# A change to a kernel

A Trainium2 kernel in Tile. Each change is traced through the code before it is run; then its result is given, and at the end why.

## The inputs

From the reference program:

~~~python
D_MODEL = 2048
BATCH = 1
SEQ = 512
DEPTH = 1
D_HGRN = D_MODEL // 2
HGRN_HEAD_DIM = 128
HGRN_HEADS = D_HGRN // HGRN_HEAD_DIM
D_CONV = D_MODEL - D_HGRN
D_MIX = D_HGRN + D_CONV
CONV_WIDTH = 3
CHUNK = 64
D_FF = -(-8 * D_MODEL // (3 * 256)) * 256
EPS = 1e-6
SPLIT_SIZES = (D_HGRN, D_HGRN, D_HGRN, D_HGRN, D_HGRN, D_CONV, D_CONV, D_CONV)
D_IN_PROJ = sum(SPLIT_SIZES)
SPLIT_OFFSETS = [int(o) for o in np.cumsum(SPLIT_SIZES)[:-1]]
kernel_name = "bidir_hgrn2_shortconv_hybrid"
_drawn_inputs = setup_inputs
def setup_inputs(seed: int = 0) -> dict:
    key = jax.random.key(seed)
    ks = jax.random.split(key, 12)
    f32 = jnp.float32
    nrm = lambda k, shape, fan_in: jax.random.normal(k, shape, f32) * (fan_in ** -0.5)
    return {
        "x": jax.random.normal(ks[0], (BATCH, SEQ, D_MODEL), f32),
        "attn_norm_w": 1.0 + 0.02 * jax.random.normal(ks[1], (DEPTH, D_MODEL), f32),
        "w_in": nrm(ks[2], (DEPTH, D_MODEL, D_IN_PROJ), D_MODEL),
        "lb_fwd": 0.1 * jax.random.normal(ks[3], (DEPTH, D_HGRN), f32),
        "lb_bwd": 0.1 * jax.random.normal(ks[4], (DEPTH, D_HGRN), f32),
        "hgrn_norm_w": 1.0 + 0.02 * jax.random.normal(ks[5], (DEPTH, D_HGRN), f32),
        "conv_w": nrm(ks[6], (DEPTH, CONV_WIDTH, D_CONV), CONV_WIDTH),
        "w_out": nrm(ks[7], (DEPTH, D_MIX, D_MODEL), D_MIX),
        "ffn_norm_w": 1.0 + 0.02 * jax.random.normal(ks[8], (DEPTH, D_MODEL), f32),
        "w_gate_up": nrm(ks[9], (DEPTH, D_MODEL, 2 * D_FF), D_MODEL),
        "w_down": nrm(ks[10], (DEPTH, D_FF, D_MODEL), D_FF),
        "final_norm_w": 1.0 + 0.02 * jax.random.normal(ks[11], (D_MODEL,), f32),
    }
def setup_inputs(seed=0):
    import zlib
    import numpy as np
    out = dict(_drawn_inputs(seed))
    spreads = {}
    factors = {'hgrn_norm_w': 7.588, 'ffn_norm_w': 4.744, 'final_norm_w': 2.903}
    for name, (base, spread) in spreads.items():
        noise = np.random.default_rng([zlib.crc32(name.encode()), seed]).standard_normal(out[name].shape)
        drawn = base * np.exp(spread * noise) if base else spread * noise
        out[name] = __import__('jax').numpy.asarray(drawn.astype(out[name].dtype))
    for name, factor in factors.items():
        out[name] = (out[name] * factor).astype(out[name].dtype)
    return out
~~~

## The kernel

This version passes the check below. Parts that the changes do not touch are left out, as marked.

~~~python
import math
from contextlib import ExitStack
import concourse.bass as bass
import concourse.tile as tile
from concourse import mybir
F32 = mybir.dt.float32
F32R = mybir.dt.float32r
I32 = mybir.dt.int32
AF = mybir.ActivationFunctionType
ALU = mybir.AluOpType
PSUM = bass.MemoryType.PSUM
DRAM = bass.MemoryType.DRAM
P = 128
T = 512
DM = 2048
KT = DM // P
# ... lines 17 to 26 left out
CG = 3
DFF = 5632
FT = DFF // P
EPS = 1e-6
H = T // 2
QW = 8 * P
NJ = [8, 8, 6]
# ... lines 34 to 41 stand in the diff
def vap(t, off, dims):
    a = t[:]
    return bass.AP(a.tensor, a.offset + off, [list(a.ap[0])] + [list(d) for d in dims])
class K:
    def __init__(self, ctx, tc):
        self.tc, self.nc, self.ctx = tc, tc.nc, ctx
        self.n = 0
        self.const = self.pool(ctx, "const", 1)
        self.wp = self.pool(ctx, "wp", 3)
        self.dp = self.pool(ctx, "dp", 1, DRAM)
    def pool(self, ctx, name, bufs, space=None, **kw):
        if space is not None:
            kw["space"] = space
        return ctx.enter_context(self.tc.tile_pool(name=name, bufs=bufs, **kw))
    def nm(self, s):
        self.n += 1
        return f"{s}_{self.n}"
    def slot(self, dt=F32, pool=None):
        return (pool or self.tp).tile([P, T], dt, tag="s", name=self.nm("s"))
    def pair(self):
        return self.tp.tile([P, 2, 2, H], F32, tag="d", name=self.nm("d"), bufs=DPF)
    def bank(self, tag):
        return self.ps.tile([P, T], F32, tag=tag, name=self.nm(tag), bufs=self.banks[tag])
# ... lines 65 to 111 left out
    def sub(self, out, a, b):
        self.nc.vector.tensor_tensor(out=out, in0=a, in1=b, op=ALU.subtract)
    def add(self, out, a, b):
        self.nc.vector.tensor_tensor(out=out, in0=a, in1=b, op=ALU.add)
    def mul(self, out, a, b):
        self.nc.vector.tensor_tensor(out=out, in0=a, in1=b, op=ALU.mult)
    def split(self, hi, lo, src):
        self.nc.scalar.copy(hi, src)
        self.sub(lo, src, hi.bitcast(F32))
    def split_scaled(self, hi, lo, src, w):
        self.nc.scalar.activation(hi, src, AF.Copy, scale=w)
        self.nc.vector.scalar_tensor_tensor(out=lo, in0=src, scalar=w, in1=hi.bitcast(F32),
                                            op0=ALU.mult, op1=ALU.subtract)
    def hl(self, src, w=None, pool=None):
        pool = pool or self.sp
        hi, lo = self.slot(F32R, pool), self.slot(F32R, pool)
        if w is None:
            self.split(hi, lo, src)
        else:
            self.split_scaled(hi, lo, src, w)
        return hi, lo
    def load(self, dram, n=DM, pieces=1):
        raw = self.wp.tile([P, DM], F32, tag="raw", name=self.nm("raw"), bufs=RAWB)
        c = n // pieces
        for i in range(pieces):
            s = slice(i * c, (i + 1) * c)
            self.nc.sync.dma_start(out=raw[:, s], in_=dram[:, s])
        return raw
    def wsplit(self, src, n=QW, pieces=1):
        hi = self.wp.tile([P, QW], F32R, tag="hi", name=self.nm("hi"), bufs=HLB)
        lo = self.wp.tile([P, QW], F32R, tag="lo", name=self.nm("lo"), bufs=HLB)
        c = n // pieces
        for i in range(pieces):
            s = slice(i * c, (i + 1) * c)
            self.split(hi[:, s], lo[:, s], src[:, s])
        return hi, lo
    def weights(self, dram, n=DM, pieces=1):
        raw = self.load(dram, n, pieces)
        p = max(1, pieces * QW // n)
        return [self.wsplit(raw[:, c:min(c + QW, n)], min(QW, n - c), p) for c in range(0, n, QW)]
    def mm3(self, out, ahi, alo, bhi, blo, start, stop, **kw):
        mm = self.nc.tensor.matmul
        mm(out, ahi, bhi, start=start, stop=False, **kw)
        mm(out, ahi, blo, start=False, stop=False, **kw)
        mm(out, alo, bhi, start=False, stop=stop, **kw)
# ... lines 157 to 163 stand in the diff
            if tick:
                tick()
        return ps
    def rstd_steps(self, sq, n, tn=T, plus=None, keep=None, over=None, fill=lambda n: None):
        nc = self.nc
        g = tn // P
        ps = self.bank("m")
        sqs = sq if isinstance(sq, list) else [sq]
        for i in range(g):
            for m, s in enumerate(sqs):
                nc.tensor.matmul(ps[:, i:i + 1], s[:, i * P:(i + 1) * P], self.ones[:, 0:1],
                                 start=m == 0, stop=m == len(sqs) - 1)
        ms = self.const.tile([P, 4], F32, tag="rs_ms", name=self.nm("ms"), bufs=2)
        fill(3)
        if keep is not None:
            nc.vector.tensor_copy(out=keep, in_=ps[:, :g])
        if plus is not None:
            self.add(ms, ps[:, :g], plus)
        nc.vector.tensor_scalar(out=ms[:, :g], in0=ps[:, :g] if plus is None else ms,
                                scalar1=1.0 / n, scalar2=EPS, op0=ALU.mult, op1=ALU.add)
        rc = self.const.tile([P, 4], F32, tag="rs_rc", name=self.nm("rc"), bufs=2)
        nc.gpsimd.tensor_tensor(out=rc[:, :g], in0=ms[:, :g], in1=self.mhalf[:, :g], op=ALU.pow)
        if over is not None:
            nc.vector.reciprocal(out=ms[:, :g], in_=over[:, :g])
            self.mul(rc[:, :g], rc[:, :g], ms[:, :g])
        fill(2)
        diag = self.slot()
        nc.vector.tensor_tensor(
            out=vap(diag, 0, [[P, g], [1, P]]), in0=vap(self.ident, 0, [[0, g], [1, P]]),
            in1=vap(rc, 0, [[1, g], [0, P]]), op=ALU.mult)
# ... lines 194 to 197 left out
    def stationary(self, Kt, B):
        kc = self.slot()
        self.nc.scalar.copy(vap(kc, 0, [[2 * B, T // (2 * B)], [B, 2], [1, B]]),
                            vap(Kt, 0, [[2 * B, T // (2 * B)], [T + B, 2], [1, B]]))
        return kc
    def recurrence(self, q, Kt, T1, V, res):
        nc = self.nc
        rp = self.rp
# ... lines 206 to 223 left out
        for lb in range(9):
            B = 1 << lb
            if B < P:
                ps = self.bank("r")
# ... lines 228 to 231 left out
            elif B == P:
                ps = self.bank("r")
                for g in range(4):
                    d = g % 2
                    t = g ^ 1
                    nc.tensor.matmul(ps[:, g * P:(g + 1) * P], Kt[:, d, g * P:(g + 1) * P],
                                     Qt[:, 1 - d, t * P:(t + 1) * P], start=True, stop=True)
            else:
                for d in range(2):
                    ps = self.bank("r")
                    tq = 256 * (1 - d)
                    for j in range(2):
                        s = 2 * d + j
                        nc.tensor.matmul(ps[:, j * 256:(j + 1) * 256],
                                         Kt[:, d, s * P:(s + 1) * P],
                                         Qt[:, 1 - d, tq:tq + 256], start=True, stop=True)
                    nc.scalar.copy(A[:, 2 * d:2 * d + 2, tq:tq + 256],
                                   vap(ps, 0, [[256, 2], [1, 256]]))
                break
            np_ = T // (2 * B)
            kap = vap(Kt, 0, [[T + B, 2], [2 * B, np_], [1, B]])
            self.mul(kap, kap, vap(Tl, 1, [[n - 1, 2], [2, np_], [0, B]]))
            if 2 * B < P:
                kc = self.stationary(Kt, 2 * B)
            qb = vap(Qt, 0, [[2 * B, np_], [1, B]])
            self.mul(qb, qb, vap(Tl, n + 1, [[2, np_], [0, B]]))
            qf = vap(Qt, T + B, [[2 * B, np_], [1, B]])
            self.mul(qf, qf, vap(Tl, 0, [[2, np_], [0, B]]))
            if B < P:
                Tn = rp.tile([P, 2, n // 2], F32, tag=f"T{n // 2}", name=self.nm("T"))
                self.mul(Tn, vap(Tl, 0, [[n, 2], [2, n // 2]]), vap(Tl, 1, [[n, 2], [2, n // 2]]))
                Tl, n = Tn, n // 2
                nc.vector.copy_predicated(Ad, vap(self.masks, lb * P, [[0, 4], [1, P]]),
                                          vap(ps, 0, [[P, 4], [1, P]]))
            else:
                nc.scalar.copy(vap(A, P, [[1280, 2], [384, 2], [1, P]]),
                               vap(ps, 0, [[256, 2], [128, 2], [1, P]]))
# ... lines 269 to 271 left out
        for s in range(4):
            nc.tensor.matmul(po, V(s), A[:, s, :], start=(s == 0), stop=(s == 3))
        res.append(po)
def body(tc, xT, small, wi, wp, wo, wg, wd, out):
# ... lines 276 to 284 stand in the diff
        fd = k.dp.tile([4, 8, P, T], F32, name="fd")
        md = k.dp.tile([KT, P, T], F32, name="md")
        gd = k.dp.tile([NH, P, T], F32, name="gd")
        zd = k.dp.tile([3, P, T], F32, name="zd")
# ... lines 289 to 291 left out
        E = mybir.EngineType
        by_hand = {E.PE, E.DVE, E.Activation}
        k.R = k.slot(pool=k.sp)
        k.rk = k.const.tile([P, 4], F32, name="rk")
# ... lines 296 to 302 stand in the diff
        h = heads(k, ctx, hT, ws, zs, wi, wp, gd, qd, vd, md)
        with tc.manual_schedule(engines=by_hand):
# ... lines 305 to 313 stand in the diff
    nc = k.nc
    col = lambda i: k.sm[:, i:i + 1]
    neg = k.const.tile([P, 8], F32, name="neg")
    nc.vector.tensor_scalar_mul(out=neg, in0=k.sm[:, C_ATT + 8:C_ATT + 16], scalar1=-1.0)
    hT, F = {}, {}
    order = [j + 4 * i for i in (0, 2, 1, 3) for j in range(4)]
    def forms(j, xa, xb):
        w = col(C_ATT + 8 + j)
        stt = nc.vector.scalar_tensor_tensor
        b11, b12, b21, b22 = xa[:, :H], xa[:, H:], xb[:, :H], xb[:, H:]
        nc.scalar.activation(xa, xa, AF.Copy, scale=col(C_ATT + j))
        yield
        k.sub(b11, b12, b11)
        stt(out=b22, in0=b22, scalar=neg[:, j:j + 1], in1=b11, op0=ALU.mult, op1=ALU.add)
        stt(out=b21, in0=b21, scalar=w, in1=b22, op0=ALU.mult, op1=ALU.add)
        yield
        todo = []
# ... lines 331 to 337 stand in the diff
            k.sub(*t)
    later = []
    def work(n):
        for _ in range(n):
            if later:
                if next(later[0], "end") == "end":
                    later.pop(0)
    raw = [[k.wp.tile([P, DM], F32, tag="raw", name=k.nm("raw"), bufs=RAWB) for _ in range(2)]
           for _ in range(2)]
    pss = [[k.bank(t) for t in "gggg"], [k.bank(t) for t in "rrrm"]]
    xs = {}
    for n, kt in enumerate(order):
        x = xs[kt] = k.slot(pool=k.hp if kt % 8 < 6 else None)
        nc.sync.dma_start(out=x, in_=xT[kt])
        if kt % 2 == 0:
            j = kt // 2
            s = slice((j % 4) * T, (j % 4 + 1) * T)
            d = slice((j % 2) * T, (j % 2 + 1) * T)
            for i in range(2):
                nc.sync.dma_start(out=raw[i][j // 4][:, s], in_=wi[i, j // 4, :, s])
# ... lines 358 to 364 stand in the diff
        sq = k.slot() if n else k.ssum
        nc.scalar.activation(sq, x, AF.Square)
        if n > 1:
            k.add(k.ssum, k.ssum, before)
        before = sq
        work(WORK)
        e = slice((kt % 4) * 256, (kt % 4 + 1) * 256)
        for i in range(2):
            for t in range(4):
                s = slice(t * P, (t + 1) * P)
                k.mm3(pss[i][t][:, :256], hT[kt][0][:, s], hT[kt][1][:, s], w[i][0][:, e],
                      w[i][1][:, e], n == 0, n == KT - 1)
        if kt >= 8:
            later.append(forms(kt - 8, xs[kt - 8], xs[kt]))
    k.add(k.ssum, k.ssum, before)
    ws = k.weights(wp[0])
    held = []
    for i in range(2):
        for t in range(4):
# ... lines 384 to 387 left out
                nc.vector.tensor_copy(out=h, in_=pss[i][t][:, :256])
            else:
                nc.scalar.copy(h, pss[i][t][:, :256])
            held.append(h)
# ... lines 392 to 398 stand in the diff
    def rows():
        rc, pb = next(rs)
        nc.scalar.copy(k.R, pb)
        nc.vector.tensor_copy(out=k.rk, in_=rc)
        for n, h in enumerate(held):
            nc.scalar.activation(h, h, AF.Copy, scale=k.rk[:, n % 4:n % 4 + 1])
            nc.sync.dma_start(out=vd[n], in_=h)
    def store(i):
        z = k.slot()
# ... lines 408 to 413 stand in the diff
            ticks[10] = lambda: next(rs)
        if i == 1:
            ticks[2] = rows
            ticks[5] = lambda: store(0)
        if i < 2:
            ticks[3] = lambda: ws.extend(k.weights(wp[i + 1]))
        else:
            b12 = load_b12(k, xT)
            ticks[2] = lambda: store(1)
            for j in range(8):
# ... lines 424 to 433 stand in the diff
            yield
# ... lines 435 to 443 stand in the diff
    got = []
    for j in range(0, 8, 2):
        x = k.slot()
        k.nc.sync.dma_start(out=vap(x, 0, [[H, 2], [1, H]]),
# ... lines 448 to 457 left out
def stream(k, hT, F, rest, xT, wp, gd, qd, md, zd):
# ... lines 459 to 464 left out
    def silu(z, out):
# ... lines 466 to 468 left out
        k.mul(z, z, s)
        nc.sync.dma_start(out=out, in_=z)
    def taps(j, h):
        k.mul(u[j], u[j], h)
        yield
        y[j] = h
        yield from conv(k, j, u.pop(j), h)
    def gated(j, b):
        m = y.pop(j)
        k.mul(m, m, b)
# ... lines 479 to 487 left out
    make = []
    def unit(rows, done):
        kind = Proj if len(make) < 3 * CG + 2 + QS // 2 else LastProj
        make.append((lambda n=len(make): kind(k, [wp[r] for r in rows], F, n > 1),
                     lambda unit, p: unit.post(p, done)))
    for h in range(1, QS, 2):
        unit([3 * h, 3 * h + 3], lambda i, z, h=h: later.append(silu(z, qd[h + i])))
    for c in range(CG):
        js = 2 * c, 2 * c + 1
        unit([33 + 3 * j for j in js], lambda i, z, js=js: u.update({js[i]: z}))
        unit([34 + 3 * j for j in js], lambda i, z, js=js: later.append(taps(js[i], z)))
        unit([32 + 3 * j for j in js], lambda i, z, js=js: later.append(gated(js[i], z)))
        for g in [(0,), (1,), (2, 3)][c]:
            unit([24 + 2 * g + i for i in range(2)],
                 lambda i, z, g=g: later.append(silu(z, gd[2 * g + i])))
    s = Stream(k, make, [len(make) - 2], len(make) - 2)
    ws = []
    end = s.steps.index((len(make) - 1, 7))
    for i in s.run(L):
        for _ in range(2):
# ... lines 508 to 510 left out
        if later and i != end + 1:
            if next(later[0], "end") == "end":
                later.pop(0)
        if i == end - B12:
            b12 = load_b12(k, xT)
        if i == end + 1:
            for j in range(8):
                k.split_scaled(hT[j][0][:, H:], hT[j][1][:, H:], b12[j],
                               k.sm[:, C_ATT + j:C_ATT + j + 1])
            zs = []
            for n in range(3):
                zs.append(k.slot(pool=None if n else k.sp))
                nc.sync.dma_start(out=zs[n], in_=zd[n])
        if i in (len(s.steps) - 4, len(s.steps) - 2):
            if not ws:
                raw = k.load(wp[33 + 6 * CG])
            c = (1 - len(ws)) * QW
            ws.insert(0, k.wsplit(raw[:, c:c + QW]))
    while later:
        if next(later[0], "end") == "end":
            later.pop(0)
    return ws, zs
# ... lines 533 to 539 stand in the diff
    act = [(kt, hT[kt]) for kt in [*range(8, KT), *range(8)]]
    pending = []
    extra = []
    count = []
    def tick():
        if pending and next(pending[0], "end") == "end":
            pending.pop(0)
    def segment():
        done, n, lead = count
        count[0] += 1
        part = lambda i: PARTS * max(0, i - lead) // (n - lead)
        for _ in range(part(done + 1) - part(done)):
            tick()
        if extra and done % EXTRA == 0 and next(extra[0], "end") == "end":
            extra.pop(0)
    def values_mm(w):
        two = [k.bank("g") for _ in range(2)]
        outs = [two[t // 2][:, (t % 2) * 256:(t % 2 + 1) * 256] for t in range(4)]
        for i, (kt, t) in enumerate((kt, t) for t in range(4) for kt in range(KT)):
            hi, lo = w[kt // 4]
            e = slice((kt % 4) * 256, (kt % 4 + 1) * 256)
            s = slice(t * P, (t + 1) * P)
            k.mm3(outs[t], hT[kt][0][:, s], hT[kt][1][:, s], hi[:, e], lo[:, e],
                  kt == 0, kt == KT - 1)
# ... lines 564 to 566 left out
    def values(srcs):
        vs = []
        for t, src in enumerate(srcs):
            v = k.rp.tile([P, 256], F32, tag="v", name=k.nm("v"), bufs=8)
            nc.scalar.activation(v, src, AF.Copy, scale=rk[:, t:t + 1])
            vs.append(v)
# ... lines 573 to 575 left out
    def evac(ps, pool=None):
        z = k.slot(pool=pool)
        k.mul(z, ps, R)
# ... lines 579 to 584 left out
    mhl = []
    order = [*range(7), *range(8, 8 + 2 * CG), 7, *range(8 + 2 * CG, KT)]
    def again():
        i = order[len(mhl)]
        if i in mixed:
            m = mixed[i]
        else:
            m = k.slot()
            nc.gpsimd.dma_start(out=m, in_=md[i])
        mhl.append((i, k.hl(m, pool=k.hp if len(mhl) < 9 else None)))
    def keep_steps(i, m):
        sq = k.slot()
        nc.scalar.activation(sq, m, AF.Square)
        yield
        k.add(ssum, ssum, sq)
        if i in order[-2:]:
            mixed[i] = m
        else:
            nc.sync.dma_start(out=md[i], in_=m)
    def keep(i, m):
        for _ in keep_steps(i, m):
            pass
    def head_rest(h, q, Kt, T1):
# ... lines 608 to 613 left out
        nc.scalar.copy(o, res[0])
# ... lines 615 to 620 left out
        k.mul(o, o, r[1])
        nc.vector.scalar_tensor_tensor(out=o, in0=o, scalar=col(C_HN + h), in1=g,
                                       op0=ALU.mult, op1=ALU.mult)
        keep(h, o)
    V = {}
    def v(i):
        if i < 2:
            V[i] = []
            for t in range(4):
                V[i].append(k.rp.tile([P, 256], F32, tag="v", name=k.nm("v"), bufs=8))
# ... lines 631 to 634 left out
    def q(h):
        if 1 <= h <= QS:
            z = Q[h] = k.slot(pool=k.sp)
# ... lines 638 to 660 left out
    def c(i):
        j = i // 3 + 2 * CG
        last = j == NCV - 1
        z = C[i % 3] = proj(32 + 3 * j + (i + 1) % 3, k.sp if i % 3 == 0 else None)
        if i % 3 == 1:
            extra.append(conv_rest(j, C[0], z, last))
        elif i % 3 == 2 and last:
            while extra:
                for _ in extra.pop(0):
                    pass
    def conv_rest(j, u, h, last):
        k.mul(u, u, h)
        yield
        y = k.slot(pool=k.sp if last else None)
# ... lines 675 to 678 left out
        k.mul(y, y, C.pop(2))
# ... lines 680 to 693 left out
    for n, window in enumerate(windows):
# ... lines 695 to 699 left out
                                                     [[P, P], [P * P, 7], [1, P]]))
            k.masks = masks
            yield
        if n == 8:
# ... lines 704 to 710 stand in the diff
        again()
    yield mhl
def out_proj(k, xT, mhl, wo, x1d, fd):
    nc = k.nc
    F = {}
    spilled = ["t1", "t2", "b22", "t3"]
    def form(name, j, src):
        p = [p for p in FORMS if FORMS[p] == name][0]
        if p in PLAIN[0]:
            nc.sync.dma_start(out=fd[spilled.index(name), j, :, :H], in_=src)
            return
        f = k.slot(F32R, k.sp)
        k.split(f[:, :H], f[:, H:], src)
# ... lines 724 to 730 stand in the diff
    total = None
    for i in range(KT):
        j = i // 2
        e = j + 8 * (i % 2)
        ws = k.weights(wo[e])
        xs = k.slot()
        nc.sync.dma_start(out=xs, in_=xT[e])
        ps = k.gemm(ws, mhl)
        x1 = k.slot()
        k.add(x1, ps, xs)
        nc.sync.dma_start(out=x1d[e], in_=x1)
        if i == 0:
# ... lines 743 to 749 stand in the diff
            k.add(total, total, xs)
        x = k.slot()
        nc.vector.scalar_tensor_tensor(out=x, in0=x1, scalar=k.sm[:, C_FFN + e:C_FFN + e + 1],
                                       in1=S, op0=ALU.mult, op1=ALU.mult)
        X[i % 2] = x
        if i % 2:
            b11, b12 = X[0][:, :H], X[0][:, H:]
            b21, b22 = X[1][:, :H], X[1][:, H:]
            form("b11", j, b11)
            form("b21", j, b21)
            form("b22", j, b22)
            k.sub(b11, b12, b11)
            form("t1", j, b11)
            k.sub(b12, b22, b12)
            form("t3", j, b12)
            k.sub(b22, b11, b22)
            form("t2", j, b22)
            k.add(b21, b21, b22)
            form("t4", j, b21)
    return F, k.rstd_steps(total, DM, over=rc)
ORDER = (1, 2, 4, 5, 6, 3, 7)
FORMS = {1: "b11", 2: "b21", 4: "t4", 5: "t1", 6: "t2", 3: "b22", 7: "t3"}
class Unit:
    def __init__(self, k, rows, F, dma=False, nj=8):
        self.k, self.rows, self.F, self.dma, self.nj = k, rows, F, dma, nj
    def load(self, row):
        n = self.nj * P
# ... lines 777 to 783 left out
    def sum(self, out, a):
        pool = self.k.nc.gpsimd
        if self.dma:
            pool.dma_start(out=out, in_=a, accum_op=ALU.add)
# ... lines 788 to 801 left out
    def wsplit(self, p):
        k, n = self.k, self.nj * P
        self.sums(p)
        src = getattr(self, {1: "a11", 2: "a12", 4: "a22", 5: "a21", 6: "a11", 3: "a12", 7: "a22"}[p])
        hi = k.wp.tile([P, QW], F32R, tag="hi", name=k.nm("hi"), bufs=HLB)[:, :n]
        k.nc.scalar.copy(hi, src)
        yield
        lo = k.wp.tile([P, QW], F32R, tag="lo", name=k.nm("lo"), bufs=HLB)[:, :n]
        k.sub(lo, src, hi.bitcast(F32))
        yield hi, lo
    def product(self, p, w):
# ... lines 813 to 818 left out
        ps = getattr(self, bank)
        for j in range(self.nj):
            s = slice(j * P, (j + 1) * P)
            bh, bl = self.F[FORMS[p], j][:2]
            k.mm3(ps[:, :H], w[0][:, s], w[1][:, s], bh, bl, start and j == 0,
                  stop and j == self.nj - 1, skip_group_check=True)
    def post(self, p):
        k = self.k
        copy = k.nc.scalar.copy
        if p == 1:
            self.g, self.v = k.slot(), k.slot()
        g, v = self.g, self.v
        if p == 1:
            copy(g[:, :H], self.b[:, :H])
        elif p == 2:
            k.add(g[:, :H], g[:, :H], self.a[:, :H])
        elif p == 5:
            copy(v[:, :H], self.d[:, :H])
        elif p == 6:
            copy(g[:, H:], self.b[:, :H])
        elif p == 3:
            k.add(g[:, H:], g[:, H:], self.d[:, :H])
            self.s = k.slot()
        elif p == 7:
            copy(v[:, H:], self.b[:, :H])
    def lower(self):
        k, s, v = self.k, self.s, self.v
# ... lines 846 to 862 stand in the diff
        mm = k.nc.tensor.matmul
        bank = {1: "b", 2: "a", 3: "d", 4: "e", 5: "d", 6: "b", 7: "b"}[p]
        start, stop = p in (1, 2, 4, 5), p in (2, 3, 4, 7)
        if start:
            setattr(self, bank, k.bank("g" if bank in "bd" else "r"))
# ... lines 868 to 876 stand in the diff
        copy = k.nc.scalar.copy
        two = lambda ps: vap(ps, 0, [[H, 2], [1, H]])
        if p == 1:
            self.G = k.pair()
            copy(self.G[:, 0], two(self.b))
        elif p == 2:
            k.add(self.G[:, 0], self.G[:, 0], two(self.a))
        elif p == 5:
            self.W = k.pair()
            copy(self.W[:, 1], two(self.d))
        elif p == 6:
            copy(self.G[:, 1], two(self.b))
        elif p == 3:
            G = self.G
# ... lines 891 to 901 stand in the diff
        k, g = self.k, self.g
        if p == 3:
            k.mul(g, g, rho)
            k.nc.scalar.activation(self.s, g, AF.Sigmoid)
        elif p == 7:
            k.mul(g, g, rho)
# ... lines 908 to 919 stand in the diff
        copy = k.nc.scalar.copy
        if p == 1:
            self.v = k.slot()[:, :H]
            copy(y[0][:, :H], self.b[:, :H])
        elif p == 2:
            k.add(y[0][:, :H], y[0][:, :H], self.a[:, :H])
        elif p == 4:
            k.add(y[1][:, :H], x[1][:, :H], self.e[:, :H])
        elif p == 5:
            copy(self.v, self.d[:, :H])
        elif p == 6:
            copy(y[0][:, H:], self.b[:, :H])
            k.add(self.v, self.v, x[1][:, H:])
        elif p == 3:
            k.add(y[0][:, H:], y[0][:, H:], self.d[:, :H])
            k.add(y[0], y[0], x[0])
            done(y[0], slice(0, T))
        elif p == 7:
            k.add(y[1][:, H:], self.v, self.b[:, :H])
            k.add(y[1][:, :H], y[1][:, :H], self.b[:, :H])
            done(y[1], slice(0, T))
class Final(Last):
    order = (1, 2, 4, 6, 7, 5, 3)
    def sums(self, p):
        k = self.k
        if p == 4:
            k.sub(self.a11, self.a11, self.a21)
        elif p == 6:
            self.sum(self.a12, self.a11)
            k.add(self.a22, self.a22, self.a11)
    def post(self, p, x, y, done):
        k = self.k
        copy = k.nc.scalar.copy
        lo, hi = slice(0, H), slice(H, T)
        if p == 1:
            copy(y[0][:, lo], self.b[:, :H])
            k.add(x[0][:, lo], x[0][:, lo], y[0][:, lo])
        elif p == 2:
            k.add(y[0][:, lo], x[0][:, lo], self.a[:, :H])
            done(y[0], lo)
        elif p == 4:
            k.add(x[1][:, lo], x[1][:, lo], self.e[:, :H])
        elif p == 6:
            k.add(x[0][:, hi], x[0][:, hi], self.b[:, :H])
        elif p == 7:
            k.add(y[1][:, lo], x[1][:, lo], self.b[:, :H])
            done(y[1], lo)
            k.add(x[1][:, hi], x[1][:, hi], self.b[:, :H])
        elif p == 5:
            k.add(y[1][:, hi], x[1][:, hi], self.d[:, :H])
            done(y[1], hi)
        elif p == 3:
            k.add(y[0][:, hi], x[0][:, hi], self.d[:, :H])
            done(y[0], hi)
class LastProj(Proj):
# ... lines 975 to 995 stand in the diff
        self.units, self.splits, self.ws = {}, {}, {}
        steps = self.steps = []
        rest = []
        n = 0
        while n < len(make):
# ... lines 1001 to 1013 left out
    def load(self, n, row):
        if row == 0:
            self.units[n] = self.make[n][0]()
        self.units[n].load(row)
    def wsplit(self, i):
        if 0 < i <= len(self.steps):
            n, p = self.steps[i - 1]
            self.ws[i - 1] = next(self.splits.pop(i - 1))
            if p in (3, 7) and n < len(self.make) - 2:
# ... lines 1023 to 1029 left out
    def post(self, i):
        n, p = self.steps[i]
        self.make[n][1](self.units[n], p)
    def run(self, L):
        for i in range(L):
            self.wsplit(i)
        for i, (n, p) in enumerate(self.steps):
# ... lines 1037 to 1042 left out
def ffn(k, F, fd, rsteps, wg, wd, hfd, x1d, out):
# ... lines 1044 to 1048 left out
    rho = []
    def form(b, j, name, src, op=None, *ab):
# ... lines 1051 to 1053 left out
        if list(FORMS)[i] in PLAIN[1 + b]:
# ... lines 1055 to 1061 left out
    def forms(b, j, h0, h1):
        b11, b12, b21, b22 = h0[:, :H], h0[:, H:], h1[:, :H], h1[:, H:]
        before = None
# ... lines 1065 to 1074 left out
    def done(n):
        def put(g):
            if n % 2 == 0:
                first.append(g)
            else:
                later.append(forms(n // 16, (n % 16) // 2, first.pop(), g))
        return put
# ... lines 1082 to 1085 left out
    def square(t, e, c):
# ... lines 1087 to 1096 left out
        else:
            sums.append(sq)
    def finish(c, end):
# ... lines 1100 to 1102 left out
        _, pb = next(rs)
        if not end:
            R = k.slot()[:, :H]
            nc.scalar.copy(R, pb[:, :H])
        yield
        for d in range(8):
            o = k.slot(pool=k.sp)
            for i in range(2):
                e = d + 8 * i
                r = pb[:, :H] if end else R
                half = o[:, i * H:(i + 1) * H]
                if e in gained:
                    k.mul(half, y[d][i][:, c], r)
# ... lines 1116 to 1118 left out
                if i:
                    (nc.scalar if d % 2 else nc.sync).dma_start(
                        out=bass.AP(out.tensor, out.offset + d * P * T + c.start,
                                    [[T, P], [8 * P * T, 2], [1, H]]),
                        in_=vap(o, 0, [[H, 2], [1, H]]))
                yield
    def fill(n):
        for _ in range(n):
# ... lines 1127 to 1129 left out
    F = [F, {}, {}, {}]
    make = []
    for n in range(FT):
        f = order[n]
        make.append((lambda f=f, n=n: GateUp(k, (wg[f], wg[FT + f]), F[0], n > 3),
                     lambda u, p, n=n: u.post(p, rho[0] if rho else None, done(n))))
# ... lines 1136 to 1142 stand in the diff
        kind = Last if d < 6 else Final
        make.append((lambda d=d, kind=kind: kind(k, (wd[d, :, c], wd[d + 8, :, c]), F[3], d > 1, NJ[2]),
                     lambda u, p, d=d: u.post(p, x[d], y[d], lambda t, c: later.append(
                             square(t, d + 8 * (t is y[d][1]), c)))))
    ends = [FT - 1, FT + 7, FT + 15]
    zipped = [0] + [n for e in ends for n in (e - 1, e + 1)] + [len(make) - 2]
# ... lines 1149 to 1155 stand in the diff
                nc.sync.dma_start(out=x[d][i], in_=x1d[d + 8 * i])
    s = Stream(k, make, zipped, len(make) - 2, begin)
    steps = s.steps
    def work():
        if later:
            if next(later[0], "end") == "end":
                later.pop(0)
    wait = []
    plain = []
    halves = []
# ... lines 1166 to 1172 stand in the diff
                nc.sync.dma_start(out=f[:, H:].bitcast(F32), in_=src[:, :H])
# ... lines 1174 to 1180 stand in the diff
            k.sub(f[:, H:], f[:, H:].bitcast(F32), f[:, :H].bitcast(F32))
        while plain and plain[0][0] <= i and len(halves) < PRATE:
            f = plain.pop(0)[1]
            nc.scalar.copy(f[:, :H], f[:, H:].bitcast(F32))
            halves.append(f)
# ... lines 1186 to 1188 left out
    for i in s.run(L):
        n, p = steps[i]
        if i:
            while wait and wait[0][0] < i:
                reload(*wait.pop(0)[1:], i - 1)
# ... lines 1194 to 1196 left out
        if i == len(steps) - 3:
            while later:
                work()
            f = finish(slice(0, H), False)
            next(f)
            fin.append(f)
        elif i > len(steps) - 3:
            while later:
                work()
            late.append(i)
            fill(FILLS[len(late) - 1])
        if i == 2:
# ... lines 1209 to 1215 stand in the diff
    while later:
        work()
    end = finish(slice(H, T), True)
    next(end)
    fill(FILLS[2])
    next(end)
    fill(KT)
    for _ in end:
        pass
    assert not wait
def layout(x, attn_norm_w, w_in, lb_fwd, lb_bwd, hgrn_norm_w, conv_w, w_out, ffn_norm_w,
# ... lines 1227 to 1235 left out
    win = w_in.reshape(KT, P, 64, P)
    order = [t for h in range(NH) for t in (h, 8 + h, 16 + h)] + [*range(32, 40)]
    order += [t for j in range(NCV) for t in (40 + j, 48 + j, 56 + j)]
    wp = win[:, :, order, :].transpose(2, 1, 0, 3).reshape(56, P, DM)
    wi = w_in[:, 3072:4096].reshape(2, 8, P, 4, 256).transpose(3, 0, 2, 1, 4).reshape(4, 2, P, DM)
    return {
        "xT": c(x[0].T).reshape(KT, P, T),
# ... lines 1243 to 1245 left out
        "wo": c(w_out.reshape(KT, P, KT, P).transpose(2, 1, 0, 3).reshape(KT, P, DM)),
        "wg": c(wgu.reshape(KT, P, 2 * FT, P).transpose(2, 1, 0, 3).reshape(2 * FT, P, DM)),
        "wd": c(wdn.reshape(FT, P, KT, P).transpose(2, 1, 0, 3).reshape(KT, P, DFF)),
    }
def kernel(**inputs):
# ... lines 1251 to 1256 left out
    args = [nc.dram_tensor(n, a.shape, mybir.dt.from_np(a.dtype), kind="ExternalInput").ap()
            for n, a in arrays.items()]
    args.append(nc.dram_tensor("outT", (KT, P, T), F32, kind="ExternalOutput").ap())
# ... lines 1260 to 1264 left out
~~~

## The check

Each version is built for the chip and then run in the instruction-level simulator with its race detector on. The run must end, and the outputs must be finite and agree with the reference within bounds. A version can fail by a data race, a semaphore race, a deadlock, NaN or inf, wrong values, a read of memory that it has not written, or a refusal by the build. The simulator fills memory that was never written with NaN and refuses most reads of bytes that still belong to an earlier tile. Tile gives a tile its slot at its first write; tiles of one tag take their slots in the order in which the code first writes them, while other ready work may be reordered; a deadlock over slots is found when the kernel is built.

## Change 1, to the kernel above

~~~diff
--- before.py
+++ after.py
@@ -34,8 +34,7 @@
 PDELAY, PRATE = 4, 4
 PLAIN = [(), (1, 2, 4), (), ()]
 RAWB, HLB = 4, 5
-SPN, TPN, HPN = 39, 9, 19
-TPF, DPF = 8, 4
+SPN, S7N, TPN, DPF, HPN = 32, 7, 8, 4, 19
 RING = 2048
 C_ATT, C_LBF, C_LBB, C_HN, C_CV, C_FFN, C_FIN = 0, 16, 24, 32, 40, 64, 80
 NSM = 96
@@ -157,7 +156,7 @@
     def gemm(self, ws, act, tick=None):
         ps = self.bank("g")
         n = len(act)
-        for i, (k, (ah, al)) in enumerate(act):
+        for i, (k, (ah, al, *_)) in enumerate(act):
             hi, lo = ws[k // 8]
             s = slice((k % 8) * P, (k % 8 + 1) * P)
             self.mm3(ps, hi[:, s], lo[:, s], ah, al, i == 0, i == n - 1)
@@ -276,9 +275,10 @@
     with ExitStack() as ctx:
         k = K(ctx, tc)
         k.constants(small)
-        k.sp = k.pool(ctx, "sp", SPN)
-        tctx = ctx.enter_context(ExitStack())
-        k.tp = k.pool(tctx, "tp", TPN, side="right")
+        k.s7 = k.sp = k.pool(ctx, "s7", S7N)
+        k.tp = k.pool(ctx, "tp", TPN)
+        xctx = ctx.enter_context(ExitStack())
+        k.xp = k.pool(xctx, "xp", KT)
         k.ps = k.pool(ctx, "ps", 1, PSUM)
         k.banks = {"g": 4, "r": 3, "m": 1}
         x1d = k.dp.tile([KT, P, T], F32, name="x1d")
@@ -296,7 +296,7 @@
         k.xsum = k.const.tile([P, 4], F32, name="xsum")
         k.ssum = k.slot(pool=k.sp)
         with ExitStack() as hctx:
-            k.hp = k.pool(hctx, "hp0", HPN)
+            k.hp = k.pool(hctx, "hp0", HPN, side="right")
             with tc.manual_schedule(engines=by_hand):
                 hT, F, rest = start(k, xT, wi, wp, vd, zd)
                 ws, zs = stream(k, hT, F, rest, xT, wp, gd, qd, md, zd)
@@ -305,9 +305,9 @@
             next(h)
         with tc.manual_schedule(engines={E.PE}):
             mhl, = h
+        xctx.close()
+        k.sp = k.pool(xctx, "sp", SPN, reuse_waits="tile")
         forms, rho = out_proj(k, xT, mhl, wo, x1d, fd)
-        tctx.close()
-        k.tp = k.pool(tctx, "tf", TPF, side="right", reuse_waits="tile")
         with tc.manual_schedule(engines=by_hand):
             ffn(k, forms, fd, rho, wg, wd, hfd, x1d, out)
 def start(k, xT, wi, wp, vd, zd):
@@ -331,7 +331,7 @@
         for i, (name, src) in enumerate((("t1", b11), ("t2", b22), ("t4", b21))):
             f = k.slot(F32R, k.sp if 3 * j + i < 5 else k.hp)
             nc.scalar.copy(f[:, :H], src)
-            F[name, j] = f[:, :H], f[:, H:]
+            F[name, j] = f[:, :H], f[:, H:], vap(f, 0, [[H, 2], [1, H]])
             todo.append((f[:, H:], src, f[:, :H].bitcast(F32)))
         yield
         for t in todo:
@@ -358,7 +358,9 @@
         if kt % 4 == 0:
             w = [[k.wp.tile([P, QW], F32R, tag=t, name=k.nm(t), bufs=HLB) for t in ("hi", "lo")]
                  for _ in range(2)]
-        hT[kt] = k.hl(x, col(C_ATT + kt))
+        t = k.xp.tile([P, 2, T], F32R, tag="x", name=k.nm("x"))
+        hT[kt] = t[:, 0], t[:, 1], t
+        k.split_scaled(t[:, 0], t[:, 1], x, col(C_ATT + kt))
         if kt % 2 == 0:
             for i in range(2):
                 k.split(w[i][0][:, d], w[i][1][:, d], raw[i][j // 4][:, s])
@@ -392,7 +394,7 @@
     act = [(kt, hT[kt]) for kt in range(KT)]
     rs = k.rstd_steps(k.ssum, DM, keep=k.xsum)
     def t3(j, x):
-        h, l = [a[:, H:].bitcast(F32) for a in hT[j + 8]]
+        h, l = [a[:, H:].bitcast(F32) for a in hT[j + 8][:2]]
         nc.vector.scalar_tensor_tensor(out=x, in0=x, scalar=col(C_ATT + j), in1=h,
                                        op0=ALU.mult, op1=ALU.subtract)
         k.sub(x, l, x)
@@ -408,6 +410,7 @@
         k.mul(z, zs[i], k.R)
         nc.sync.dma_start(out=zd[i], in_=z)
     zs = []
+    lo, hi = slice(0, H), slice(H, T)
     for i in range(3):
         ticks = [lambda: work(WORK2)] * KT
         if i == 0:
@@ -424,10 +427,8 @@
                 ticks[8 + j] = lambda j=j: t3(j, b12[j])
         zs.append(k.gemm([ws.pop(0) for _ in range(2)], act, tick=lambda: ticks.pop(0)()))
     for j in range(8):
-        F["b11", j] = [a[:, :H] for a in hT[j]]
-        F["b21", j] = [a[:, :H] for a in hT[j + 8]]
-        F["b22", j] = [a[:, H:] for a in hT[j + 8]]
-        F["t3", j] = [a[:, H:] for a in hT[j]]
+        for name, kt, c in (("b11", j, lo), ("b21", j + 8, lo), ("b22", j + 8, hi), ("t3", j, hi)):
+            F[name, j] = *[a[:, c] for a in hT[kt][:2]], hT[kt][2][:, :, c]
     def rest():
         while later:
             work(1)
@@ -435,9 +436,9 @@
         store(2)
         yield
         for j in range(8):
-            hi, lo = F["t3", j]
-            nc.scalar.copy(hi, b12[j])
-            k.sub(lo, b12[j], hi.bitcast(F32))
+            h, l, _ = F["t3", j]
+            nc.scalar.copy(h, b12[j])
+            k.sub(l, b12[j], h.bitcast(F32))
             yield
     return hT, F, rest()
 def load_b12(k, xT):
@@ -533,7 +534,7 @@
 def heads(k, ctx, hT, w0, z0, wi, wp, gd, qd, vd, md):
     nc = k.nc
     rctx = ExitStack()
-    k.rp = k.pool(rctx, "rp", 1, reuse_waits="tile")
+    k.rp = k.pool(rctx, "rp", 1, side="right", reuse_waits="tile")
     masks = k.rp.tile([P, 7, P], I32, name="masks")
     col = lambda i: k.sm[:, i:i + 1]
     R, rk, ssum = k.R, k.rk, k.ssum
@@ -704,7 +705,7 @@
             while pending:
                 tick()
             rctx.close()
-            k.hp = k.pool(ctx, "hp", HPN, reuse_waits="tile")
+            k.hp = k.pool(ctx, "hp", HPN, side="right", reuse_waits="tile")
             for _ in range(9):
                 again()
     while len(mhl) < KT:
@@ -724,7 +725,7 @@
         if name in spilled:
             nc.sync.dma_start(out=fd[spilled.index(name), j], in_=f.bitcast(F32))
         else:
-            F[name, j] = (f[:, :H], f[:, H:], f)
+            F[name, j] = (f[:, :H], f[:, H:], vap(f, 0, [[H, 2], [1, H]]))
     steps = k.rstd_steps(k.ssum, DM, plus=k.xsum)
     next(steps)
     X = {}
@@ -743,7 +744,7 @@
             total = k.slot()
             nc.scalar.activation(total, x1, AF.Square)
             rc, pb = next(steps)
-            S = k.slot(pool=k.sp)
+            S = k.slot(pool=k.s7)
             nc.scalar.copy(S, pb)
         else:
             nc.scalar.activation(xs, x1, AF.Square)
@@ -846,17 +847,6 @@
         k.add(s[:, H:], v[:, H:], v[:, :H])
         k.add(s[:, :H], v[:, H:], self.e[:, :H])
         return s
-class Proj(Unit):
-    def post(self, p, done):
-        super().post(p)
-        k = self.k
-        if p == 3:
-            k.mul(self.g, self.g, k.R)
-            done(0, self.g)
-        elif p == 7:
-            s = self.lower()
-            k.mul(s, s, k.R)
-            done(1, s)
 class Wide(Unit):
     def product(self, p, w):
         k = self.k
@@ -868,9 +858,10 @@
         ps = getattr(self, bank)
         for j in range(self.nj):
             s = slice(j * P, (j + 1) * P)
-            f = self.F[FORMS[p], j][2]
-            mm(ps, w[0][:, s], f, start=start and j == 0, stop=False, skip_group_check=True)
-            mm(ps[:, H:], w[1][:, s], f[:, :H], start=False, stop=stop and j == self.nj - 1,
+            bh, _, f = self.F[FORMS[p], j]
+            mm(vap(ps, 0, [[H, 2], [1, H]]), w[0][:, s], f, start=start and j == 0, stop=False,
+               skip_group_check=True)
+            mm(ps[:, H:], w[1][:, s], bh, start=False, stop=stop and j == self.nj - 1,
                skip_group_check=True)
     def post(self, p):
         k = self.k
@@ -891,11 +882,24 @@
             k.add(G[:, 1], G[:, 1], two(self.d))
             k.add(G[:, :, 0], G[:, :, 0], G[:, :, 1])
         elif p == 7:
-            W = self.W
-            copy(W[:, 0], two(self.b))
-            k.add(W[:, 1], W[:, 1], W[:, 0])
-            k.add(W[:, 0], W[:, 0], two(self.e))
-            k.add(W[:, :, 0], W[:, :, 0], W[:, :, 1])
+            copy(self.W[:, 0], two(self.b))
+            self.lower()
+    def lower(self):
+        k, W = self.k, self.W
+        k.add(W[:, 1], W[:, 1], W[:, 0])
+        k.add(W[:, 0], W[:, 0], vap(self.e, 0, [[H, 2], [1, H]]))
+        k.add(W[:, :, 0], W[:, :, 0], W[:, :, 1])
+class Proj(Wide):
+    def post(self, p, done):
+        super().post(p)
+        if p in (3, 7):
+            self.scaled(p // 7, done)
+    def scaled(self, i, done):
+        k = self.k
+        z = k.slot()
+        two = lambda t: vap(t, 0, [[H, 2], [1, H]])
+        k.mul(two(z), (self.G, self.W)[i][:, :, 0], two(k.R))
+        done(i, z)
 class GateUp(Unit):
     def post(self, p, rho, done):
         super().post(p)
@@ -908,12 +912,12 @@
             k.mul(g, g, self.s)
             k.mul(g, g, self.lower())
             done(g)
-class Down(Wide):
+class Down(Unit):
     def post(self, p, add0, add1):
         super().post(p)
         if p == 7:
-            for out, t in ((add0, self.G), (add1, self.W)):
-                self.k.nc.gpsimd.dma_start(out=out, in_=t[:, :, 0], accum_op=ALU.add)
+            for out, t in ((add0, self.g), (add1, self.lower())):
+                self.k.nc.gpsimd.dma_start(out=out, in_=t, accum_op=ALU.add)
 class Last(Unit):
     def post(self, p, x, y, done):
         k = self.k
@@ -975,21 +979,19 @@
     order = Final.order
     sums = Final.sums
     def post(self, p, done):
-        k = self.k
-        if p == 5:
-            k.nc.scalar.copy(self.v[:, :H], self.d[:, :H])
-            self.s = k.slot()
-            s = self.lower()
-            k.mul(s, s, k.R)
-            done(1, s)
-        elif p == 7:
-            k.nc.scalar.copy(self.v[:, H:], self.b[:, :H])
-        elif p == 3:
-            k.add(self.g[:, H:], self.g[:, H:], self.d[:, :H])
-            k.mul(self.g, self.g, k.R)
-            done(0, self.g)
+        copy = self.k.nc.scalar.copy
+        two = lambda ps: vap(ps, 0, [[H, 2], [1, H]])
+        if p == 7:
+            self.W = self.k.pair()
+            copy(self.W[:, 0], two(self.b))
+        elif p == 5:
+            copy(self.W[:, 1], two(self.d))
+            self.lower()
+            self.scaled(1, done)
         else:
-            Unit.post(self, p)
+            Wide.post(self, p)
+            if p == 3:
+                self.scaled(0, done)
 class Stream:
     def __init__(self, k, make, zipped, last, begin=None):
         self.k, self.make, self.last, self.begin = k, make, last, begin
@@ -1136,7 +1138,7 @@
     for b in range(2):
         c = slice(b * DM, (b + 1) * DM)
         for d in range(8):
-            make.append((lambda b=b, c=c, d=d: Down(k, (wd[d, :, c], wd[d + 8, :, c]), F[1 + b], True),
+            make.append((lambda b=b, c=c, d=d: Down(k, (wd[d, :, c], wd[d + 8, :, c]), F[1 + b]),
                          lambda u, p, d=d: u.post(p, x1d[d], x1d[d + 8])))
     c = slice(2 * DM, DFF)
     for d in range(8):
@@ -1149,7 +1151,7 @@
     def begin(n, p):
         d = n - ends[2] - 1
         if d >= 0 and p == 1:
-            y[d] = [k.slot(pool=k.hp if d < 3 else k.sp if d < 7 or e == d else None)
+            y[d] = [k.slot(pool=k.hp if d < 3 else k.sp if d < 7 else k.s7 if e == d else None)
                     for e in (d, d + 8)]
             x[d] = [k.slot() for e in (d, d + 8)]
             for i in range(2):
@@ -1166,7 +1168,8 @@
     def reload(phase, p, step):
         nj = 8 if phase == 0 else NJ[phase - 1]
         for j in range(nj):
-            f = k.slot(F32R, pool=k.hp if p in (5, 6) or p == 3 and nj == 8 and j < HPN - 16 else k.sp)
+            mine = k.hp if p in (5, 6) or p == 3 and nj == 8 and j < HPN - 16 else k.s7 if p == 3 else k.sp
+            f = k.slot(F32R, pool=mine)
             i = list(FORMS).index(p)
             src = fd[i - 3, j] if phase == 0 else hfd[phase - 1, j, i]
             if p in PLAIN[phase]:
@@ -1174,7 +1177,7 @@
                 plain.append((step + PDELAY, f))
             else:
                 nc.sync.dma_start(out=f.bitcast(F32), in_=src)
-            F[phase][FORMS[p], j] = (f[:, :H], f[:, H:], f)
+            F[phase][FORMS[p], j] = (f[:, :H], f[:, H:], vap(f, 0, [[H, 2], [1, H]]))
     def splits_due(i):
         while halves:
             f = halves.pop(0)
@@ -1209,7 +1212,7 @@
             next(rsteps)
         if i == 5:
             _, pb = next(rsteps)
-            rho.append(k.slot(pool=k.sp))
+            rho.append(k.slot(pool=k.s7))
             nc.scalar.copy(rho[0], pb)
         if n in ends:
             wait.append((i + (2 if p in (5, 6, 3) else 0), ends.index(n) + 1, p))
~~~

### Trace

1. The hunks in order.
- Constants: `SPN` 39→32, new `S7N` 7, `TPN` 9→8, `TPF` gone.
- `gemm` unpacks `(ah, al, *_)`.
- `body`: `k.s7 = k.sp` (7 slots); `tp` on the left for the whole run; `xp` of `KT` tiles in `xctx`; `hp0`, `rp` and `hp` on the right. After `mhl, = h`, `xctx` closes and a new `sp` of 32 opens.
- `start`: hT becomes one `[P, 2, T]` tile from `xp`; F entries gain a third view; `t3` and `rest` unpack accordingly.
- `out_proj`: third element is a view; `S` goes to `s7`.
- `Proj` is rebuilt on `Wide` with `pair()` tiles and `scaled`; `Wide.product` changes its rhs and out views; `Down` becomes a `Unit` without its dma flag; `LastProj.post` is rewritten.
- `ffn`: some y, reload and `rho` tiles go to `s7`.

2. Space for the final phase. A slot is 512·4 = 2048 B. Before: sp 78 KiB, tf 8·2 + 4·4 = 32, hp 38, total 148 KiB. After: s7 14, sp 64, tp 32, hp 38, total 148 KiB. In the start phase, s7 14 + tp 32 + xp 16·4 = 64 + hp0 38 is also 148 KiB. The peak of these two phases has not grown.

3. Space for the heads phase. The left holds 14 + 32 + 64 = 110 KiB, which leaves the 38 KiB of `hp0` for `rp`, plus any slack. Printed `rp` tiles are masks 3.5 KiB, v 8 KiB and the `T` tiles; others lie in left-out lines and cannot be summed. Nothing printed shows an overflow.

4. Pool order. The left stack is const, wp, s7, tp, xp, and `xctx.close()` removes its top. On the right, hp0 closes with `hctx` before rp opens, and `rctx.close()` precedes hp. Every removal is last-in first-out. The new `sp` has `reuse_waits="tile"`, so its tiles wait on the old hT readers.

5. Is the third view of each F entry right? For a slot, `vap(f, 0, [[H, 2], [1, H]])` covers elements 0..511 as hi then lo. For hT, `hT[kt][2][:, :, c]` takes columns c of rows 0 and 1, again hi then lo. `("b11", j, lo)`, `("b21", j + 8, lo)`, `("b22", j + 8, hi)` and `("t3", j, hi)` match the removed lines. `rest` writes `h` and `l`, which are halves of the same tile that the third view reads. These agree.

6. `Wide.product`. The first matmul writes 512 fp32 columns, one 2 KiB bank: w hi·b hi in 0..255 and w hi·b lo in 256..511. The second adds w lo·b hi in 256..511. At j=0 `start` covers the whole bank, and later matmuls have `start=False`, which the Trainium skill's PSUM page describes as adding where the bit is set. The three products end in two halves.

7. `Proj`. G is `[P, 2, 2, H]`; at p=3 `G[:, :, 0]` receives the sum of both product halves, giving `[P, 2, H]`, and `two(k.R)` has that shape. `scaled(3 // 7)` gives i=0 and `scaled(7 // 7)` gives i=1. For `LastProj`, order 1, 2, 4, 6, 7, 5, 3: W[:, 0] is written at 7, W[:, 1] at 5, then `lower` reads both plus bank e from p=4. Each byte is written before its read. `Down` now calls `Unit.lower`, which returns `s`, a full `[P, T]` tile that matches add1.

8. First use of the 7 slots in `s7`. `k.R` and `k.ssum` take 2. In `forms`, `3 * j + i < 5` takes 5. The hT tiles now sit in xp, so the total is exactly 7. The other 24 − 5 = 19 forms match `HPN`. The start phase fits.

9. Who else allocates from `k.sp` before it is rebound? In heads, `again()` calls `k.hl(m, pool=k.hp if len(mhl) < 9 else None)`. Does `None` mean `tp`? In `slot` it would, but `hl` begins `pool = pool or self.sp`, so `None` means `k.sp`. During heads that name is the 7-slot `s7`: the rebinding `k.sp = k.pool(xctx, "sp", SPN, ...)` comes after `mhl, = h`.

10. Count those calls. At n == 8, `for _ in range(9): again()` makes entries 0..8 in `hp`, 18 tiles of 19. `while len(mhl) < KT: again()` then makes entries 9..15, all before `yield mhl`. Seven entries with hi and lo make 14 tiles of tag "s" in `s7`. With the old pool, 39 slots included the 32 freed from hT, so 14 fitted. In the new pool those bytes belong to `xp`, under another tag and pool.

11. Can the 14 tiles share 7 slots in turn? `gemm(ws, mhl)` runs over all 16 entries in each of the 16 iterations of `out_proj`. Tile 1 of the 14 is last read in iteration i=15. Even with all 7 slots free, entries 9, 10, 11 and the hi of 12 fill them. The lo of entry 12 needs a release that comes only after gemm 15. Gemm 0 already reads that lo. `k.ssum` also remains live until `rstd_steps(k.ssum, DM, plus=k.xsum)` in `out_proj`, so at most 6 slots are open and the block arrives one tile earlier.

12. Could reordering or left-out code help? The cycle is bound by data and, from the last gemm back to the first, by the four `g` banks: lo split → slot release → last gemm → first gemm's group → lo split. PE is scheduled by hand in heads, and in `out_proj` `total` and `k.ssum` work do not free mhl tiles. Lines 711 onward print `again()` and `yield mhl` with no rebinding between, and `hl` and `again` are outside the diff. Opening the 32-slot `sp` later does not move tiles already requested from `s7`.

13. Later uses: `S`, `rho`, the p=3 reload and late y tiles also draw on `s7`, but they come after the blocked tiles and are reached only if those got slots.

14. Weighing: the views, PSUM halves and pool order close. The rp space total stays unprovable from the printed lines, a lesser risk of refusal. The mhl demand of 14 simultaneous tiles on at most 6 free slots is certain on every schedule. The forecast is a slot deadlock, found when the kernel is built.

Verdict before the run: it deadlocks (chance of passing: 4 in 100).

### Result

The version deadlocked.

~~~text
DeadlockException: Deadlock detected!
Tile raw_1190_7574 (needed by I-7575, InstDMACopy from kernel.py::137) is waiting for a slot of tag 'raw' of pool 'wp' (bufs=4); all of that tag's slots are held by raw_1140_7244, raw_1149_7312, raw_1165_7409, raw_1174_7477.
Tile hi_1143_7250 (needed by I-7252, InstTensorCopy from kernel.py::118) is waiting for a slot of tag 'hi' of pool 'wp' (bufs=5); all of that tag's slots are held by hi_1113_7077, hi_1115_7081, hi_1125_7149, hi_1127_7153, hi_1141_7246.
Tile s_1099_7040 (needed by I-7042, InstTensorCopy from kernel.py::118) is waiting for a slot of tag 's' of pool 's7' (bufs=7); all of that tag's slots are held by s_1086_6971, s_1090_7022, s_1091_7023, s_1093_7028, s_1094_7029, s_1096_7034, s_1097_7035.
If the tiles on a line above must be live at the same time, raise bufs= for their tag or give some of them another tag.
  line 1263, in kernel: with tile.TileContext(nc) as tc:
~~~

## Trying a fix

Steps 9 to 12 found this fault. `s_1099_7040` waits on tag 's' of pool 's7' (bufs=7), whose seven slots are held. Entries 9 to 15 need `SPN`'s pool, so `xp` must close and `sp` open before the last `while len(mhl) < KT:`.

~~~diff
--- before.py
+++ after.py
@@ -301,11 +301,9 @@
                 hT, F, rest = start(k, xT, wi, wp, vd, zd)
                 ws, zs = stream(k, hT, F, rest, xT, wp, gd, qd, md, zd)
-        h = heads(k, ctx, hT, ws, zs, wi, wp, gd, qd, vd, md)
+        h = heads(k, ctx, xctx, hT, ws, zs, wi, wp, gd, qd, vd, md)
         with tc.manual_schedule(engines=by_hand):
             next(h)
         with tc.manual_schedule(engines={E.PE}):
             mhl, = h
-        xctx.close()
-        k.sp = k.pool(xctx, "sp", SPN, reuse_waits="tile")
         forms, rho = out_proj(k, xT, mhl, wo, x1d, fd)
         with tc.manual_schedule(engines=by_hand):
@@ -532,5 +530,5 @@
             later.pop(0)
     return ws, zs
-def heads(k, ctx, hT, w0, z0, wi, wp, gd, qd, vd, md):
+def heads(k, ctx, xctx, hT, w0, z0, wi, wp, gd, qd, vd, md):
     nc = k.nc
     rctx = ExitStack()
@@ -709,4 +707,6 @@
             for _ in range(9):
                 again()
+    xctx.close()
+    k.sp = k.pool(xctx, "sp", SPN, reuse_waits="tile")
     while len(mhl) < KT:
         again()
~~~

The window loop has issued the hT readers, and `again()` reads none, so `xp` can close there. Fourteen tiles fit in 32 slots. With them, 18 kept forms of j=0..5 fill `sp`; those of j=6 wait until gemm 15 frees the fourteen, and gemm 15 needs no form. In `ffn`, 24 kept forms and 8 reloads make 32. The space total is unchanged. The risks are left-out readers and a second slot cycle in `ffn`; both look smaller than the fault removed. Chance of passing: 83 in 100.

The patched version passed the check.

The run confirms that opening `sp` before the last `while len(mhl) < KT:` cures the fault for the check; the patched version was not run on a chip. "Entries 9 to 15 need `SPN`'s pool" is too strong: some pairs could stay in `s7`, chosen in `again()`. That the window loop holds the last hT readers rested on left-out lines.

## Why change 1 failed

The deciding rule, from message and code, is that tiles live together need that many slots. `gemm(ws, mhl)` reads all 16 entries in each of 16 iterations, so no pair outside `hp` can hand its slots to a later one. Before the change the same default drew on one `sp` of 39 slots, which was open from the start of `body`. The waits on `raw` and `hi` are likely downstream, since weights stay held behind the first blocked gemm.

On a chip. The build stops while the instructions are being ordered, so no program exists and nothing reaches a chip.

The trace in hindsight. The verdict was right. Steps 9 to 11 decided it: `None` falls back to `k.sp`, and 14 tiles meet 7 slots. The predicted block, one tile before the lo of entry 12, fits the waiting tile.

Step 11 is right that `k.ssum` lives until `rstd_steps` in `out_proj`, but wrong that it takes the seventh slot. `k.ssum` was named before `start`, so it is none of the listed holders, whose numbers are all 1086 or more. The matmuls of `rstd_steps` that read it stand before the first gemm and need none of the fourteen tiles, so its slot can be released before the block. The seventh holder is likely the last conv's `y`, kept in `mixed` for entry 15; left-out lines do not let this be settled.

Step 9 asks who else allocates from `k.sp` but follows only `again()`. The printed `zs[0]` in `stream`, and in `heads` `Q[h]`, the `c` projections with `i % 3 == 0` and the last conv's `y`, draw on the same seven slots.

The space doubt of step 3 was not the fault: the patched version passes without moving `rp`.

To carry over. When a pool name is rebound to a smaller pool or its reopening moves later, follow every default such as `pool or self.sp` up to the reopening, and count the tiles that must be live together there, as a later repeated consumer can make them.
